# A change to a kernel

A Trainium2 kernel in Tile. Each change is traced through the code before it is run; then its result is given, and at the end why.

## The inputs

From the reference program:

~~~python
D_MODEL = 1024
BATCH = 1
SEQ = 128
DEPTH = 2
DEC_BATCH = 1
DEC_SEQ = 512
PAST_LEN = 128
GRID_W = 64
N_MOD = 9
D_FF = 2816
EPS = 1e-6
POOL_GROUPS = 4
POOL_GW = 64
POOL_W = POOL_GROUPS * POOL_GW
POOL_WINDOWS = (2, 4, 8, 16)
SGU_GROUPS = 4
SGU_GW = 64
SGU_W = SGU_GROUPS * SGU_GW
CHUNK = 128
MLA_HEADS = 8
QK_NOPE = 64
QK_ROPE = 32
V_HEAD = 64
Q_LORA = 256
KV_LORA = 128
MLA_W = MLA_HEADS * V_HEAD
ROPE_THETA = 10000.0
Q_BLOCK = 128
CONV_W = 256
CONV_K = 3
N_BRANCH = 4
IN_WIDTHS = (POOL_W, SGU_W, SGU_W, Q_LORA, KV_LORA, QK_ROPE, CONV_W, CONV_W, CONV_W)
IN_SPLITS = tuple(int(v) for v in np.cumsum(IN_WIDTHS)[:-1])
D_IN = int(sum(IN_WIDTHS))
kernel_name = 'hybrid_diffusion_parallel_mixer_step'
_drawn_inputs = setup_inputs
def setup_inputs(seed: int = 0) -> dict:
    key = jax.random.key(seed)
    ks = iter(jax.random.split(key, 40))
    def nrm(shape, scale):
        return jax.random.normal(next(ks), shape, jnp.float32) * scale
    def gain(shape):
        return 1.0 + nrm(shape, 0.02)
    D, L = D_MODEL, DEPTH
    return {
        'x_prompt': nrm((BATCH, SEQ, D), 1.0),
        'x_sample': nrm((DEC_BATCH, DEC_SEQ, D), 1.0),
        'cache_ckv': nrm((DEC_BATCH, DEPTH, PAST_LEN, KV_LORA), 1.0),
        'cache_krope': nrm((DEC_BATCH, DEPTH, PAST_LEN, QK_ROPE), 1.0),
        'c': nrm((DEC_BATCH, D), 1.0),
        'c_ctx': nrm((D,), 1.0),
        'w_mod': nrm((L, D, N_MOD * D), 0.5 * D ** -0.5),
        'b_mod': nrm((L, N_MOD * D), 0.01),
        'g_pre': gain((L, 3, D)),
        'g_post': gain((L, 3, D)),
        'w_ffn_gu': nrm((L, 2, D, 2 * D_FF), D ** -0.5),
        'w_ffn_dn': nrm((L, 2, D_FF, D), D_FF ** -0.5),
        'w_in': nrm((L, D, D_IN), D ** -0.5),
        'w_pool': nrm((L, POOL_GROUPS, POOL_GW, POOL_GW), POOL_GW ** -0.5),
        'pool_scale': gain((L, POOL_W)),
        'g_sgu': gain((L, SGU_W)),
        'w_sgu': nrm((L, SGU_GROUPS, CHUNK, CHUNK), CHUNK ** -0.5),
        'b_sgu': 1.0 + nrm((L, SGU_GROUPS, CHUNK), 0.01),
        'g_q': gain((L, Q_LORA)),
        'w_uq': nrm((L, Q_LORA, MLA_HEADS * (QK_NOPE + QK_ROPE)), Q_LORA ** -0.5),
        'g_kv': gain((L, KV_LORA)),
        'w_ukv': nrm((L, KV_LORA, MLA_HEADS * (QK_NOPE + V_HEAD)), KV_LORA ** -0.5),
        'conv_w': nrm((L, CONV_K, CONV_W), CONV_K ** -0.5),
        'w_br_pool': nrm((L, POOL_W, D), POOL_W ** -0.5),
        'w_br_sgu': nrm((L, SGU_W, D), SGU_W ** -0.5),
        'w_br_mla': nrm((L, MLA_W, D), MLA_W ** -0.5),
        'w_br_conv': nrm((L, CONV_W, D), CONV_W ** -0.5),
        'w_gate': nrm((L, D, N_BRANCH * D), D ** -0.5),
        'b_gate': nrm((L, N_BRANCH * D), 0.01),
        'w_o': nrm((L, D, D), D ** -0.5),
    }
def setup_inputs(seed=0):
    import zlib
    import numpy as np
    out = dict(_drawn_inputs(seed))
    spreads = {}
    factors = {'cache_ckv': 8.0,
     'cache_krope': 8.0,
     'b_mod': 2.977,
     'g_post': 5.329,
     'pool_scale': 8.0,
     'g_sgu': 8.0,
     'b_sgu': 8.0,
     'g_q': 8.0,
     'g_kv': 2.87,
     'b_gate': 8.0}
    for name, (base, spread) in spreads.items():
        noise = np.random.default_rng([zlib.crc32(name.encode()), seed]).standard_normal(out[name].shape)
        drawn = base * np.exp(spread * noise) if base else spread * noise
        out[name] = __import__('jax').numpy.asarray(drawn.astype(out[name].dtype))
    for name, factor in factors.items():
        out[name] = (out[name] * factor).astype(out[name].dtype)
    return out
~~~

## The kernel

This version passes the check below. Parts that the changes do not touch are left out, as marked.

~~~python
from contextlib import ExitStack
import numpy as np
import concourse.bass as bass
import concourse.tile as tile
from concourse import mybir
from concourse.masks import make_identity
F32 = mybir.dt.float32
F32R = mybir.dt.float32r
BF16 = mybir.dt.bfloat16
I32 = mybir.dt.int32
AF = mybir.ActivationFunctionType
ALU = mybir.AluOpType
AX = mybir.AxisListType
P = 128
DEPTH = 2
D = 1024
KC = 8
# ... lines 18 to 27 left out
PADW = 672
PO, SO = 8, 152
PTW = 5 * 256 + P
WN = 4 * NK + 2 * 1152 + 2 * PTW + T
Z_KV, Z_KR, Z_CQ, Z_ZP, Z_T, Z_C, Z_SQ = 0, T, 2 * T, 4 * T, 4 * T + 2 * PADW, 4 * T + 5 * PADW, 4 * T + 7 * PADW
LN2 = 0.6931471805599453
C_BMOD, C_GPRE, C_GPOST, C_BGATE = 0, 72, 96, 120
C_PSC, C_GSGU, C_GQ, C_GKV, C_CONV = 152, 154, 156, 158, 159
C_N = 165
# ... lines 37 to 44 stand in the diff
        self.n = 0
    def nm(self, s):
        self.n += 1
        return f"{s}_{self.n}"
    def setup(self):
        tc, nc, ctx, a = self.tc, self.nc, self.ctx, self.a
        pool = lambda name, bufs, **kw: ctx.enter_context(tc.tile_pool(name=name, bufs=bufs, **kw))
        self.const = pool("const", 1)
        self.slots = pool("slots", 1)
        self.wp = pool("wp", 3)
        self.tp = pool("tp", 4)
# ... lines 56 to 67 left out
        self.par, self.mod, self.co = [], [], []
        for l in range(DEPTH):
            pt = c.tile([P, C_N], F32, name=f"par{l}")
            nc.scalar.dma_start(pt, a["params"][l])
            self.par.append(pt)
            self.mod.append(c.tile([P, 72, 2], F32, name=f"mod{l}"))
            self.co.append(c.tile([P, 6, KC, 2], F32, name=f"co{l}"))
        self.bg = c.tile([P, DEPTH, 32], F32, name="bg")
        for l in range(DEPTH):
            nc.vector.tensor_scalar_mul(self.bg[:, l, :], self.par[l][:, C_BGATE:C_BGATE + 32], 0.5)
        self.d_sc = self.dram.tile([P, 2, D], F32, name="d_sc")
        self.d_x = self.dram.tile([P, KC, T], F32, name="d_x")
        self.d_acc = self.dram.tile([KC, P, T], F32, name="d_acc")
    def ps(self):
        return self.psum.tile([P, 2, 512], F32, tag="ps", name=self.nm("ps"))
    def t3(self):
        return self.tp.tile([P, HW], F32, tag="t3", name=self.nm("t3"), bufs=5)
    def t6(self):
        return self.tp.tile([P, T], F32, tag="t6", name=self.nm("t6"), bufs=4)
    def s6(self):
        return self.tp.tile([P, T], F32, tag="s6", name=self.nm("s6"), bufs=3)
    def slot(self, s, dt):
        return self.slots.tile([P, KC, T], dt, tag=s, name=self.nm("slot" + s))
    def unit_tile(self, small, w, dt, tag):
        if small:
            return self.sp.tile([P, 256], dt, tag="s" + tag, name=self.nm("s" + tag),
                                bufs=2 if tag == "raw" else 3)[:, :w]
        return self.wp.tile([P, 1024], dt, tag=tag, name=self.nm(tag))[:, :w]
    def advance(self, small, upto):
        nc = self.nc
        st = self.streams[small]
        plan = st["plan"]
        n = st["limit"]
# ... lines 101 to 112 stand in the diff
            lo = self.unit_tile(small, w, F32R, "wl")
# ... lines 114 to 119 stand in the diff
    def step(self, name=None, k=0):
        for _ in range(k):
            next(self.gens[name], None)
    def run(self, tasks):
        small = lambda u: u.shape[-1] <= 256
        self.streams = [dict(plan=[(u, t.lo) for t in tasks for u in t.units if small(u) == k],
                             dma=0, split=0, get=0, raw=[], out=[]) for k in (False, True)]
        for st in self.streams:
            st["limit"] = len(st["plan"])
        self.gens = {}
        self.sp = None
        for t in tasks:
            ws = []
            for u in t.units:
                st = self.streams[small(u)]
                st["get"] += 1
                self.advance(small(u), st["get"])
# ... lines 137 to 143 stand in the diff
                if self.side is not None:
                    next(self.side, None)
    def mm3(self, out, sts, mvs):
        nc = self.nc
        n = len(sts)
        for k in range(n):
            (sh, sl), (mh, ml) = sts[k], mvs[k]
            nc.tensor.matmul(out, sh, mh, start=(k == 0), stop=False)
            nc.tensor.matmul(out, sh, ml, start=False, stop=False)
            nc.tensor.matmul(out, sl, mh, start=False, stop=(k == n - 1))
    def proj(self, ps, w, nk, mv, halves=(0, 1), k0=0, first=True, last=True):
        self.projs([(ps, w)], nk, mv, halves, k0, first, last)
    def projs(self, pw, nk, mv, halves, k0=0, first=True, last=True, hook=None):
# ... lines 157 to 164 stand in the diff
                    for hf in halves:
                        nc.tensor.matmul(ps[:, hf, :HW], st[:, ws], m[:, k0 + k, hf * HW:(hf + 1) * HW],
                                         start=(first and k == 0 and i == 0),
                                         stop=(last and k == nk - 1 and i == 2))
    def rsqrt(self, y, src, v, tmp, scale, v2=lambda t: t):
        nc = self.nc
        k = LN2 * 2.0 ** -23
        nc.scalar.activation(v2(v), src, AF.Identity, bias=self.eps[:], scale=scale)
        nc.scalar.activation(tmp, v.bitcast(I32), AF.Exp, bias=self.rsb[:, 1:2], scale=-k)
        nc.scalar.activation(y, v.bitcast(I32), AF.Exp, bias=self.rsb[:, 0:1], scale=-0.5 * k)
        nc.vector.scalar_tensor_tensor(tmp, tmp, -0.5, v, op0=ALU.mult, op1=ALU.mult)
        nc.vector.scalar_tensor_tensor(y, tmp, 1.5 + 1.67e-4, y, op0=ALU.add, op1=ALU.mult)
        nc.vector.scalar_tensor_tensor(tmp, y, -0.5, v, op0=ALU.mult, op1=ALU.mult)
        nc.vector.tensor_mul(tmp, tmp, y)
        nc.vector.scalar_tensor_tensor(y, tmp, 1.5, y, op0=ALU.add, op1=ALU.mult)
    def rms_r(self, y, ssq, scale):
        nc = self.nc
        n = ssq.shape[-1]
        ps = self.ps()
        for i in range(n // HW):
            nc.tensor.matmul(ps[:, i, :HW], self.ones, ssq[:, i * HW:(i + 1) * HW], start=True, stop=True)
        if n == HW:
            self.rsqrt(y, ps[:, 0, :HW], self.t3(), self.t3(), scale)
        else:
            self.rsqrt(y, ps[:, :, :HW], self.t6(), self.t6(), scale,
                       lambda t: t.rearrange("p (a b) -> p a b", a=2))
    def cond_silu(self):
        nc, a = self.nc, self.a
        sc = self.fp.tile([P, 2, D], F32, tag="sc", name=self.nm("sc"))
        self.sc = sc
# ... lines 195 to 208 stand in the diff
        loads = []
        def load(i):
            if i < len(todo):
                l, s, c = todo[i]
                wm = self.fp.tile([P, D], F32, tag="wm", name=self.nm("wm"), bufs=bufs)
                nc.sync.dma_start(wm, a["w_mod"][l, s * KC + c])
                loads.append(wm)
        for i in range(bufs - 1):
            load(i)
        yield
        for i, (l, s, c) in enumerate(todo):
            load(i + bufs - 1)
            wm = loads.pop(0)
            ch = s * KC + c
            for j in range(2):
                junk = self.fp.tile([P, D], BF16, tag="junk", name=self.nm("junk"), bufs=1)
# ... lines 225 to 247 stand in the diff
        nc = self.nc
        s = slice(hf * HW, (hf + 1) * HW)
        if post is not None:
            l, st = post
            ge = self.co[l][:, 3 + st]
            r1 = self.R[:, s]
            self.rms_r(r1, self.ssq[:, s], 0.25 / D)
            yield
        acc = self.acc[:, s]
        loc = lambda b, e: slice(b - hf * HW, e - hf * HW)
        late = nxt = None
# ... lines 259 to 264 left out
        if post is not None:
            nxt = scaled(self.f, 0, r1)
        for c in range(KC):
            q = nxt
            if post is not None:
                nxt = scaled(self.f, c + 1, r1)
                for (b, e, cd) in self.segs(hf):
                    nc.vector.scalar_tensor_tensor(self.x[:, c, b:e], q[:, loc(b, e)],
                                                   ge[:, c, cd:cd + 1], self.x[:, c, b:e],
                                                   op0=ALU.mult, op1=ALU.add)
            if out is not None:
                nc.sync.dma_start(out[:, c, s], self.x[:, c, s])
            if pre is not None:
                q = acc if c == 0 else (q if q is not None else self.t3())
                nc.scalar.activation(q, self.x[:, c, s], AF.Square)
                if late is not None:
                    nc.vector.tensor_add(acc, acc, late)
                late = q if c else None
            yield
        if pre is None:
            return
        nc.vector.tensor_add(acc, acc, late)
        l, st = pre
        r2 = self.R[:, s]
        self.rms_r(r2, acc, 1.0 / D)
        yield
        if self.hn is None:
            self.hn = (self.slot(self.hs[0], F32R), self.slot(self.hs[1], F32R))
        late = None
        nxt = scaled(self.x, 0, r2)
        for c in range(KC + 1):
            if c < KC:
                h = nxt
                nxt = scaled(self.x, c + 1, r2)
                for (b, e, cd) in self.segs(hf):
                    nc.scalar.activation(h[:, loc(b, e)], h[:, loc(b, e)], AF.Identity,
                                         bias=self.mod[l][:, 3 * st * KC + c, cd:cd + 1],
                                         scale=self.co[l][:, st, c, cd:cd + 1])
                nc.scalar.copy(self.hn[0][:, c, s], h)
            if late is not None:
                k, hk = late
                nc.vector.tensor_sub(self.hn[1][:, k, s], hk, self.hn[0][:, k, s].bitcast(F32))
            late = (c, h) if c < KC else None
            yield
    def evac_branch(self, ps, c, hf, prev):
        nc = self.nc
        s = slice(hf * HW, (hf + 1) * HW)
        if prev:
# ... lines 313 to 321 left out
    def boundary(self, prev, cur, post, pre):
        tasks = []
        def begin():
            prev["tail_begin"]()
            self.ssq, self.acc, self.R = self.s6(), self.s6(), self.s6()
            self.hn = prev["hn"]() if prev["hn"] is not None else None
            for hf in (0, 1):
                self.gens[hf] = self.chain(hf, post, pre, self.a["y"] if pre is None else None)
        def switch():
            prev["end"]()
            if pre is not None:
                self.h = self.hn
                cur["switch"]()
        def finish():
            for _ in self.gens[0]:
                pass
            if cur is not None:
                cur["begin"]()
        fst, snd = 1, 0
        tasks.append(Task("b_begin", begin))
        tail = prev["tail"]
        for mk in tail:
            tasks.append(mk(fst))
        steps = (0, 1, 2, 2, 2, 1, 1, 0, 1, 3, 3, 3) if len(tail) == 12 else (0, 1, 2, 2, 2, 2, 0, 4)
        for mk, n in zip(tail, steps):
            t = mk(snd)
            t.gen = (fst, n)
            tasks.append(t)
        tasks.append(Task("b_switch", switch, gen=(fst, 99)))
        if cur is None:
            tasks.append(Task("b_fin", finish))
            return tasks
        tasks.append(cur["pair"](fst, snd))
        steps = (2, 2, 2, 2, 0, 1, 4, 4) if len(cur["head"]) == 10 else (2, 2, 2, 2, 0, 4)
        for mk, n in zip(cur["head"][2:], steps):
            t = mk(fst)
            t.gen = (snd, n)
            tasks.append(t)
        tasks.append(Task("b_fin", finish))
        for mk in cur["head"]:
            t = mk(snd)
            t.side = cur["side"]
            tasks.append(t)
        return tasks
    def ffn(self, l, st, mod_todo, first=False):
        a, nc = self.a, self.nc
        wg = a["w_gu"][2 * l + st // 2]
        wd = a["w_dn"][2 * l + st // 2]
        S = {}
        def begin():
            self.ph = ExitStack()
            self.fp = self.ph.enter_context(self.tc.tile_pool(name=self.nm("ffn"), bufs=1))
            self.side = None
            if mod_todo:
                self.cond_silu()
                self.side = self.mods(mod_todo)
            S["act"] = None
        def end():
            if self.side is not None:
                for _ in self.side:
                    pass
            self.side = None
            self.ph.close()
        def gate_out(jj, ps, halves):
            t = S["t", jj, halves] = self.t6()
            for v, p in self.views(t, ps, halves):
                nc.scalar.activation(v, p, AF.Tanh, scale=0.5)
                nc.vector.scalar_tensor_tensor(v, v, 1.0, p, op0=ALU.add, op1=ALU.mult)
        def up_out(jj, ps, halves):
            t = S["t", jj, halves]
            for v, p in self.views(t, ps, halves):
                nc.vector.tensor_mul(v, v, p)
            s = slice(halves[0] * HW, (halves[-1] + 1) * HW)
            self.split(S["act"][0][:, jj, s], S["act"][1][:, jj, s], t[:, s])
        def new_act(j):
            if S.get("part") != j:
                S["part"] = j
                S["act"] = [self.fp.tile([P, max(PARTS), T], F32R, tag=f"act{i}", name=self.nm("act"))
                            for i in range(2)]
        def gate(j, jj, halves, side=0):
            def fn(w):
# ... lines 403 to 406 left out
                gate_out(jj, ps, halves)
            return Task("gate", fn, (wg[j, 0],), side)
        def up(j, jj, halves, side=0):
            def fn(w):
                ps = self.ps()
                self.proj(ps, w, KC, self.h, halves)
                up_out(jj, ps, halves)
            return Task("up", fn, (wg[j, 1],), side)
        def pair(hf, snd):
# ... lines 416 to 422 stand in the diff
        nhead = 0 if first else 5
        head = []
        for j in range(nhead):
            head.append(lambda hf, j=j: gate(j, j, (hf,)))
# ... lines 427 to 439 stand in the diff
        for part, nj in enumerate(PARTS):
            for jj in range(nj):
                j = j0 + jj
# ... lines 443 to 449 stand in the diff
                break
            for c in range(KC):
                def dn(w, c=c, part=part, nj=nj):
                    if c == 0 and part == 0:
                        self.f = self.slot(self.fs, F32)
                    ps = self.ps()
# ... lines 456 to 461 left out
                mid.append(Task("down", dn, (wd[c][:, j0 * P:(j0 + nj) * P],), 1))
            j0 += nj
        def dn2(c, hf):
# ... lines 465 to 468 left out
            return Task("down2", fn, (wd[c][:, j0 * P:NJ * P],))
        tail += [lambda hf, c=c: dn2(c, hf) for c in range(KC)]
        return head, pair, mid, tail, begin, end
# ... lines 472 to 474 left out
        hf = halves[0]
        return [(t[:, hf * HW:(hf + 1) * HW], ps[:, hf, :HW])]
    def mixer(self, l):
        a, nc = self.a, self.nc
        par = self.par[l]
# ... lines 480 to 483 left out
        def switch():
            self.ph = ExitStack()
            M["p"] = self.ph.enter_context(self.tc.tile_pool(name=self.nm("mix"), bufs=1))
            self.sp = M["p"]
            self.streams[True]["limit"] = len(self.streams[True]["plan"]) * (l + 1) // DEPTH
            M["Z"] = M["p"].tile([P, WN], F32, tag="W", name=self.nm("Z"))
        def begin():
            pool.dma_start(self.d_x, self.x)
            sa = M["A"] = self.slots.tile([P, KC * T], F32, tag=self.xs, name=self.nm("sa"))
            M["cs"] = sa[:, KC * T - T:]
            pool.dma_start(M["cs"], a["rope"])
            M["att"] = sa[:, 2 * T + P:6 * T + P].rearrange("p (a t) -> p a t", a=4)
            sb = self.slots.tile([P, KC * T], F32R, tag=self.fs, name=self.nm("sb"))
            M["sb"] = sb
            M["cqn"] = [sb[:, i * 2 * T:(i + 1) * 2 * T].rearrange("p (a t) -> p a t", a=2) for i in range(2)]
            o = 4 * T
            M["ckvT"] = [sb[:, o + i * NK:o + (i + 1) * NK] for i in range(2)]
            for b in (0, 3):
                M["br", b] = [M["p"].tile([P, 2, T], F32R, tag=f"br{b}{i}", name=self.nm("br")) for i in range(2)]
            M["ck"], M["kr"] = sa[:, 0:NK], sa[:, NK:2 * NK]
            pool.dma_start(M["ck"][:, TP:TP + 128], a["c_ckv"][l])
            pool.dma_start(M["kr"][64:96, TP:TP + 128], a["c_kr"][l])
        def raw_out(name, o, ps, hf):
# ... lines 507 to 509 left out
            sq = {"ckv": 0, "cq0": T, "cq1": T}.get(name)
            if sq is not None:
# ... lines 512 to 517 left out
                    act.activation(d, ps[:, hf, :HW], AF.Square)
        def in_raw(name, o, hf):
            def fn(w):
                ps = self.ps()
                self.proj(ps, w, KC, self.h, (hf,))
                raw_out(name, o, ps, hf)
            return Task("in_" + name, fn, (iu[name],))
# ... lines 525 to 531 stand in the diff
        def padded(buf, hf):
            if hf == 0:
                return ((slice(PO, PO + TP), slice(0, TP)), (slice(SO, SO + HW - TP), slice(TP, HW)))
            return ((slice(SO + HW - TP, SO + TS), slice(0, HW)),)
        def pads(x):
            pool.memset(x[:, 0:PO], 0.0)
            pool.memset(x[:, PO + TP:SO], 0.0)
# ... lines 539 to 541 left out
        def in_zp(cc, hf):
# ... lines 543 to 550 left out
            return Task("in_zp", fn, (iu[f"zp{cc}"],))
# ... lines 552 to 555 left out
        def norm_kv():
            Z = M["Z"]
            ck = M["ck"]
            r = self.t6()
            self.rms_r(r, Z[:, Z_SQ:Z_SQ + T], 1.0 / 128)
            for d, b, e in ((0, 0, TP), (TP + 128, TP, T)):
                dve.scalar_tensor_tensor(ck[:, d:d + e - b], Z[:, Z_KV + b:Z_KV + e], par[:, C_GKV:C_GKV + 1],
                                         r[:, b:e], op0=ALU.mult, op1=ALU.mult)
            self.split(M["ckvT"][0], M["ckvT"][1], ck)
# ... lines 565 to 568 left out
        def norm_q():
            Z = M["Z"]
            r = self.t6()
            self.rms_r(r, Z[:, Z_SQ + T:Z_SQ + 2 * T], 1.0 / 256)
            for i in range(2):
                n = self.t6()
                dve.scalar_tensor_tensor(n, Z[:, Z_CQ + i * T:Z_CQ + (i + 1) * T], par[:, C_GQ + i:C_GQ + i + 1],
                                         r, op0=ALU.mult, op1=ALU.mult)
                self.split(M["cqn"][0][:, i, :], M["cqn"][1][:, i, :], n)
        def rope(dst, src, segs):
            t1, t2 = self.t6(), self.t6()
            cs = M["cs"]
            if len(src.shape) == 3:
# ... lines 582 to 588 left out
        def pooling(cc):
# ... lines 590 to 599 left out
            lo, hi = PO, PADW - PO
            dve.tensor_mul(ic[0:64, lo:hi], s1[0:64, lo:hi], ic[0:64, lo:hi])
            dve.tensor_mul(ic[64:128, lo:hi], s2[64:128, lo:hi], ic[64:128, lo:hi])
            t = self.t6()
            for o, b, n in ((PO, 0, TP), (SO, TP, TS)):
                dve.tensor_sub(t[:, b:b + n], ic[:, o:o + n], x[:, o:o + n])
            self.split(M["br", 0][0][:, cc, :], M["br", 0][1][:, cc, :], t)
        def pool_out(cc):
            def fn(w):
# ... lines 609 to 611 left out
                t = self.t6()
                dve.tensor_scalar_mul(two(t), ps[:, :, :HW], par[:, C_PSC + cc:C_PSC + cc + 1])
                self.split(d[0][:, 0, :], d[1][:, 0, :], t)
            return Task("pool_out", fn, (a["w_pool"][l],))
        def conv_buf(i):
            return M["Z"][:, Z_C + i * PADW:Z_C + (i + 1) * PADW]
        def in_zc(cc, hf):
            def fn(w):
                hs = (0, 1) if hf is None else (hf,)
# ... lines 621 to 625 left out
            return Task("in_zc", fn, (iu[f"zc{cc}"],))
        def in_zx(cc, hf):
            def fn(w):
                hs = (0, 1) if hf is None else (hf,)
# ... lines 630 to 640 left out
                lo, hi = PO, PADW - PO
# ... lines 642 to 830 left out
        mid = [conv_out(0), Task("pooling", lambda: pooling(0)), Task("norm_kv", norm_kv), in_zc(1, None),
# ... lines 832 to 843 left out
        for n, (hp, e, part) in enumerate(steps):
# ... lines 845 to 848 left out
            if nxt:
                mid.append(a_score(*nxt))
                if nxt[2] == 1 and nxt[1] == 1 and nxt[0] < 3:
                    mid.append(a_k(nxt[0] + 1))
            mid += f[1:]
            mid.append(a_pv(hp, e, part))
            if nxt and nxt[2] == 1 and n + 2 < len(steps):
                mid.append(a_q(*steps[n + 2][:2]))
            if e == 1 and part == 1 and hp < 3:
                mid.append(a_v(hp + 1))
# ... lines 859 to 862 left out
        def att_end():
            W = M["p"].tile([P, WN], F32R, tag="W", name=self.nm("W"))
# ... lines 865 to 867 left out
            for i in range(4):
                self.split(M["br", 2][0][:, i, :], M["br", 2][1][:, i, :], M["att"][:, i, :])
        def in_v(w0, w1):
            A = M["A"]
            v = A[:, 2 * T:2 * T + 1280]
            st = self.tp.tile([P, 4, 8], F32, tag="st", name=self.nm("st"), bufs=1)
            for tl0, n in ((0, 4), (4, 1)):
                ps = self.ps()
                pv = ps.rearrange("p a (b c) -> p (a b) c", c=256)
                for i in range(n):
                    s = slice((tl0 + i) * P, (tl0 + i + 1) * P)
                    ws = [(w[0][:, k * 256:(k + 1) * 256], w[1][:, k * 256:(k + 1) * 256])
                          for w in (w0, w1) for k in range(4)]
                    self.mm3(pv[:, i, :], [(self.h[0][:, k, s], self.h[1][:, k, s]) for k in range(KC)], ws)
# ... lines 882 to 888 left out
            self.split(M["vn"][0], M["vn"][1], v)
        def sgu(w):
            wh, wl = w
            bt = self.t3()[:, :256].rearrange("p (a b) -> p a b", a=2)
            for g in range(4):
                pool.dma_start(bt[64 * (g % 2):64 * (g % 2) + 64, g // 2, :],
                               a["b_sgu"][l, g].partition_broadcast(64))
            vh, vl = M["vn"]
            b = M["A"][:, 4 * T:6 * T]
            p1 = self.ps()
            pv1 = p1.rearrange("p a (b c) -> p (a b) c", c=256)
            for cc in range(2):
                p0 = self.ps()
                pv0 = p0.rearrange("p a (b c) -> p (a b) c", c=256)
                ws = slice(cc * 256, (cc + 1) * 256)
                for i in range(5):
                    o = pv0[:, i, :] if i < 4 else pv1[:, cc, :]
                    vs = slice(i * 256 + cc * P, i * 256 + (cc + 1) * P)
                    self.mm3(o, [(vh[:, vs], vl[:, vs])], [(wh[:, ws], wl[:, ws])])
                for e in range(2):
                    r = slice(64 * e, 64 * e + 64)
                    gs = par[r, C_GSGU + cc:C_GSGU + cc + 1]
                    for src, t0, n in ((pv0[r, 0:4, e * P:(e + 1) * P], 0, 4),
                                       (pv1[r, cc:cc + 1, e * P:(e + 1) * P], 4, 1)):
                        dst = b[r, cc * T + t0 * P:cc * T + (t0 + n) * P].rearrange("p (a b) -> p a b", a=n)
                        dve.scalar_tensor_tensor(dst, src, gs, bt[r, cc:cc + 1, :].to_broadcast([64, n, P]),
                                                 op0=ALU.mult, op1=ALU.add)
            M["br", 1] = [M["p"].tile([P, 2, T], F32R, tag=f"br0{i}", name=self.nm("br")) for i in range(2)]
            for cc in range(2):
                s = slice(cc * T, (cc + 1) * T)
                dve.tensor_mul(b[:, s], b[:, s], M["A"][:, s])
                self.split(M["br", 1][0][:, cc, :], M["br", 1][1][:, cc, :], b[:, s])
        def merge_begin():
            M["mh"] = [self.slot(self.xs, F32R), self.slot(self.fs, F32R)]
            M["acc"] = {}
            load_acc(0)
            load_acc(1)
        mid.append(Task("att_end", att_end))
        mid += [Task("in_u", lambda w: in_u(w, 0), (iu["u0"],)), Task("in_u", lambda w: in_u(w, 1), (iu["u1"],))]
        mid.append(Task("in_v", in_v, (a["w_v"][l, 0], a["w_v"][l, 1])))
        mid.append(gate(0, 1))
        mid.append(Task("sgu", sgu, (a["w_sgu"][l],)))
        mid.append(gate(0, 2))
        mid.append(Task("merge_begin", merge_begin))
        mid += [branch(0, 1), branch(0, 2)]
        for c in range(1, KC):
            mid += [gate(c, 1), branch(c, 1), gate(c, 2), branch(c, 2)]
# ... lines 936 to 941 left out
        def w_o(c, hf):
# ... lines 943 to 946 left out
            return Task("w_o", fn, (a["w_o"][l, c],))
        tail = [lambda hf, c=c: w_o(c, hf) for c in range(KC)]
        def end():
            self.sp = None
            self.ph.close()
        return dict(head=head, pair=pair, mid=mid, tail=tail, switch=switch, begin=begin, tail_begin=tail_begin,
                    end=end, M=M)
    def build(self):
        nc, a = self.nc, self.a
        self.setup()
        self.xs, self.fs, self.hs = "A", "B", ("C", "D")
        self.x = self.slot("A", F32)
# ... lines 959 to 998 stand in the diff
        nop = lambda: None
        tasks = [Task("start", start)]
        prev = None
        for l in range(DEPTH):
            for st in range(3):
                if st == 1:
                    m = self.mixer(l)
                    cur = dict(head=m["head"], pair=m["pair"], mid=m["mid"], tail=m["tail"], switch=m["switch"], begin=m["begin"],
                               tail_begin=m["tail_begin"], side=0, end=m["end"], hn=lambda m=m: m["M"]["mh"])
                else:
# ... lines 1009 to 1017 stand in the diff
        tasks += self.boundary(prev, None, pl, None)
        self.run(tasks)
def body(tc, a):
    with ExitStack() as ctx:
        with tc.manual_schedule():
            Kernel(tc, ctx, a).build()
def _rope_table():
    f32 = np.float32
    rows = TS // 64
    r = np.repeat(np.arange(rows), 64).astype(f32)
    col = np.tile(np.arange(64), rows).astype(f32)
    freqs = (f32(10000.0) ** (-(f32(2.0) * np.arange(8, dtype=f32)) / f32(16))).astype(f32)
    ang = np.stack([r[:, None] * freqs, col[:, None] * freqs], axis=1).astype(f32)
    cos, sin = np.cos(ang).astype(f32), np.sin(ang).astype(f32)
    t = np.zeros((P, T), f32)
# ... lines 1033 to 1039 left out
def _icnt_table():
    t = np.zeros((2, P, PADW), np.float32)
    for g, w in enumerate((2, 4, 8, 16)):
        for o, n in ((PO, TP), (SO, TS)):
            i = np.arange(n)
            cnt = np.clip(i + w - w // 2, 0, n) - np.clip(i - w // 2, 0, n)
            t[g // 2, (g % 2) * 64:(g % 2) * 64 + 64, o:o + n] = (1.0 / cnt).astype(np.float32)
    return t
def _swap32(w):
    return np.concatenate([w[..., 8:16], w[..., 0:8], w[..., 24:32], w[..., 16:24]], axis=-1)
def _units(w, m=P):
    k, n = w.shape
    return w.reshape(k // P, P, n // m, m).transpose(2, 1, 0, 3).reshape(n // m, P, k // P * m)
def _feat(v):
    return v.reshape(-1, P).T
def layout(i):
    i = {k: np.asarray(v) for k, v in i.items()}
    c = np.ascontiguousarray
    o = {}
# ... lines 1059 to 1064 stand in the diff
         _feat(i["pool_scale"][l]), _feat(i["g_sgu"][l]), _feat(i["g_q"][l]), _feat(i["g_kv"][l]),
         _feat(i["conv_w"][l])], axis=1) for l in range(DEPTH)])
    gu = i["w_ffn_gu"].reshape(DEPTH * 2, KC, P, 2, NJ, P)
    o["w_gu"] = gu.transpose(0, 4, 3, 2, 1, 5).reshape(DEPTH * 2, NJ, 2, P, KC * P)
    o["w_dn"] = np.stack([_units(i["w_ffn_dn"][l, s]) for l in range(DEPTH) for s in range(2)])
    w_in = i["w_in"]
    cols = {"zp0": 0, "zp1": 128, "u0": 256, "u1": 384, "cq0": 768, "cq1": 896, "ckv": 1024,
            "zb0": 1184, "zb1": 1312, "zc0": 1440, "zc1": 1568, "zx0": 1696, "zx1": 1824}
    ins = []
    for l in range(DEPTH):
        us = []
        for n in IN_UNITS:
            if n == "kr":
                w = w_in[l][:, 1152:1184]
                w = np.concatenate([np.zeros((D, 64), np.float32), w, _swap32(w)], axis=1)
            else:
                w = w_in[l][:, cols[n]:cols[n] + P]
            us.append(_units(w)[0])
        ins.append(np.stack(us))
    o["w_in"] = np.stack(ins)
    o["w_v"] = np.stack([_units(w_in[l][:, 512:768], 256)[0].reshape(P, 2, 1024).transpose(1, 0, 2)
                         for l in range(DEPTH)])
    pl = np.zeros((DEPTH, P, 2, P), np.float32)
# ... lines 1088 to 1094 left out
    uq = np.concatenate([uq, _swap32(uq[..., 64:96])], axis=-1)
    uq = uq.reshape(DEPTH, 2, P, 4, 2, P).transpose(0, 3, 2, 4, 1, 5).reshape(DEPTH, 4, P, 512)
    ukv = i["w_ukv"].reshape(DEPTH, P, 4, 2, 2, 64).transpose(0, 2, 1, 4, 3, 5).reshape(DEPTH, 4, P, 256)
    o["w_att"] = np.concatenate([uq, ukv], axis=-1)
    o["w_gate"] = np.stack([_units(i["w_gate"][l]).reshape(4, KC, P, KC * P) for l in range(DEPTH)])
    br = np.concatenate([i["w_br_pool"], i["w_br_conv"], i["w_br_sgu"], i["w_br_mla"]], axis=1)
    o["w_br"] = np.stack([_units(br[l]) for l in range(DEPTH)])
    o["w_o"] = np.stack([_units(i["w_o"][l]) for l in range(DEPTH)])
# ... lines 1103 to 1108 left out
def kernel(**inputs):
# ... lines 1110 to 1113 left out
    for name, v in layout(inputs).items():
        arrays["in_" + name] = v
        aps[name] = nc.dram_tensor("in_" + name, v.shape, mybir.dt.from_np(v.dtype), kind="ExternalInput").ap()
    for name, shape in OUTS.items():
        aps[name] = nc.dram_tensor("out_" + name, shape, F32, kind="ExternalOutput").ap()
# ... lines 1119 to 1121 left out
    y = r["out_y"].transpose(1, 0, 2).reshape(D, T).T
    return (np.ascontiguousarray(y[:TP][None]), np.ascontiguousarray(y[TP:][None]),
            np.ascontiguousarray(r["out_s_ckv"].transpose(0, 2, 1)[None]),
            np.ascontiguousarray(r["out_s_kr"].transpose(0, 2, 1)[None]))
~~~

## The check

Each version is built for the chip and then run in the instruction-level simulator with its race detector on. The run must end, and the outputs must be finite and agree with the reference within bounds. A version can fail by a data race, a semaphore race, a deadlock, NaN or inf, wrong values, a read of memory that it has not written, or a refusal by the build. The simulator fills memory that was never written with NaN and refuses most reads of bytes that still belong to an earlier tile. Tile gives a tile its slot at its first write; tiles of one tag take their slots in the order in which the code first writes them, while other ready work may be reordered; a deadlock over slots is found when the kernel is built.

## Change 1, to the kernel above

~~~diff
--- before.py
+++ after.py
@@ -37,8 +37,8 @@
 IN_UNITS = ("ckv", "kr", "cq0", "cq1", "zp0", "zp1", "zc0", "zx0", "zb0",
             "zc1", "zx1", "zb1", "u0", "u1")
 class Task:
-    def __init__(self, name, fn, units=(), side=0, gen=(None, 0), lo="v"):
-        self.name, self.fn, self.units, self.side, self.gen, self.lo = name, fn, units, side, gen, lo
+    def __init__(self, name, fn, units=(), side=0, gen=(None, 0), lo="v", ahead=2):
+        self.name, self.fn, self.units, self.side, self.gen, self.lo, self.ahead = name, fn, units, side, gen, lo, ahead
 class Kernel:
     def __init__(self, tc, ctx, a):
         self.tc, self.nc, self.ctx, self.a = tc, tc.nc, ctx, a
@@ -101,12 +101,7 @@
         if small and self.sp is None:
             return
         while st["split"] < min(n, upto):
-            while st["dma"] < min(n, st["split"] + (2 if small else 3)):
-                ap = plan[st["dma"]][0]
-                r = self.unit_tile(small, ap.shape[-1], F32, "raw")
-                nc.sync.dma_start(r, ap)
-                st["raw"].append(r)
-                st["dma"] += 1
+            self.fetch(small)
             r = st["raw"].pop(0)
             w = r.shape[-1]
             h = self.unit_tile(small, w, F32R, "wh")
@@ -114,6 +109,14 @@
             self.split(h, lo, r, nc.gpsimd if plan[st["split"]][1] == "g" else nc.vector)
             st["out"].append((h, lo))
             st["split"] += 1
+    def fetch(self, small):
+        st = self.streams[small]
+        while st["dma"] < min(st["limit"], st["split"] + (2 if small else 3)):
+            ap = st["plan"][st["dma"]][0]
+            r = self.unit_tile(small, ap.shape[-1], F32, "raw")
+            self.nc.sync.dma_start(r, ap)
+            st["raw"].append(r)
+            st["dma"] += 1
     def split(self, h, lo, src, eng=None):
         self.nc.scalar.copy(h, src)
         (eng or self.nc.vector).tensor_sub(lo, src, h.bitcast(F32))
@@ -137,7 +140,7 @@
                 ws.append(st["out"].pop(0))
             if t.units:
                 for k in (True, False):
-                    self.advance(k, self.streams[k]["get"] + 2)
+                    self.advance(k, self.streams[k]["get"] + t.ahead)
             self.step(*t.gen)
             t.fn(*ws)
             for _ in range(t.side):
@@ -157,8 +160,8 @@
         mh, ml = mv
         nc = self.nc
         for k in range(nk):
-            if hook is not None and k == nk // 2:
-                hook()
+            if hook is not None:
+                hook(k)
             ws = slice(k * P, (k + 1) * P)
             for ps, (wh, wl) in pw:
                 for i, (st, m) in enumerate(((wh, mh), (wl, mh), (wh, ml))):
@@ -195,14 +198,14 @@
         if self.sc_ready:
             nc.sync.dma_start(sc, self.d_sc)
             return
+        nc.sync.dma_start(sc, a["cond"].partition_broadcast(P))
         for j in range(2):
-            nc.sync.dma_start(sc[:, j, :], a["cond"][j].partition_broadcast(P))
-        th = self.fp.tile([P, 2 * D], F32, tag="th", name="th", bufs=1)
-        th = th.rearrange("p (a b) -> p a b", a=2)
-        for j in range(2):
-            nc.scalar.activation(th[:, j, :], sc[:, j, :], AF.Tanh, scale=0.5)
-            nc.vector.scalar_tensor_tensor(sc[:, j, :], th[:, j, :], 1.0, sc[:, j, :], op0=ALU.add, op1=ALU.mult)
-        nc.gpsimd.dma_start(self.d_sc, sc)
+            for i in range(2):
+                s = sc[:, j, i * 512:(i + 1) * 512]
+                t = self.t6()[:, :512]
+                nc.scalar.activation(t, s, AF.Tanh, scale=0.5)
+                nc.vector.scalar_tensor_tensor(s, t, 1.0, s, op0=ALU.add, op1=ALU.mult)
+        nc.sync.dma_start(self.d_sc, sc)
         self.sc_ready = True
     def mods(self, todo, bufs=2):
         nc, a = self.nc, self.a
@@ -225,23 +228,24 @@
                 nc.vector.tensor_tensor_reduce(
                     junk, wm, self.sc[:, j, :], 0.5, self.par[l][:, C_BMOD + ch:C_BMOD + ch + 1],
                     ALU.mult, ALU.add, self.mod[l][:, ch, j:j + 1])
-            if s % 3 == 1:
-                self.pre_gain(l, s, c, c + 1)
-            elif s % 3 == 2 and c == KC - 1:
-                self.post_gain(l, s)
+            if c == KC - 1:
+                self.section_done(l, s)
             yield
-    def pre_gain(self, l, s, c, e):
-        st = s // 3
-        for j in range(2):
-            self.nc.vector.scalar_tensor_tensor(
-                self.co[l][:, st, c:e, j], self.mod[l][:, s * KC + c:s * KC + e, j], 1.0,
-                self.par[l][:, C_GPRE + st * KC + c:C_GPRE + st * KC + e], op0=ALU.add, op1=ALU.mult)
-    def post_gain(self, l, s):
-        st = s // 3
-        for j in range(2):
-            self.nc.vector.scalar_tensor_tensor(
-                self.co[l][:, 3 + st, :, j], self.mod[l][:, s * KC:(s + 1) * KC, j], 0.5 if st == 1 else 0.25,
-                self.par[l][:, C_GPOST + st * KC:C_GPOST + (st + 1) * KC], op0=ALU.mult, op1=ALU.mult)
+    def section_done(self, l, s):
+        nc = self.nc
+        which, st = s % 3, s // 3
+        m = self.mod[l][:, s * KC:(s + 1) * KC, :]
+        if which == 1:
+            g = self.par[l][:, C_GPRE + st * KC:C_GPRE + (st + 1) * KC]
+            for j in range(2):
+                nc.vector.scalar_tensor_tensor(self.co[l][:, st, :, j], m[:, :, j], 1.0, g,
+                                               op0=ALU.add, op1=ALU.mult)
+        elif which == 2:
+            g = self.par[l][:, C_GPOST + st * KC:C_GPOST + (st + 1) * KC]
+            for j in range(2):
+                nc.vector.scalar_tensor_tensor(self.co[l][:, 3 + st, :, j], m[:, :, j],
+                                               0.5 if st == 1 else 0.25, g,
+                                               op0=ALU.mult, op1=ALU.mult)
     def segs(self, hf):
         return ((0, TP, 0), (TP, HW, 1)) if hf == 0 else ((HW, T, 1),)
     def chain(self, hf, post=None, pre=None, out=None):
@@ -416,7 +420,7 @@
             def fn(w0, w1):
                 new_act(0)
                 p0, p1 = self.ps(), self.ps()
-                self.projs([(p0, w0), (p1, w1)], KC, self.h, (hf,), hook=lambda: self.step(snd, 1))
+                self.projs([(p0, w0), (p1, w1)], KC, self.h, (hf,), hook=lambda k: self.step(snd, k == KC // 2))
                 gate_out(0, p0, (hf,))
                 up_out(0, p1, (hf,))
             return Task("pair", fn, (wg[0, 0], wg[0, 1]))
@@ -427,13 +431,17 @@
             head.append(lambda hf, j=j: up(j, j, (hf,)))
         mid = []
         if first:
-            def pair_fn(w0, w1):
+            def first_fn(*ws):
+                p = [self.ps() for _ in ws]
+                self.projs(list(zip(p, ws)), KC, self.h, (0, 1), hook=self.first_hook)
+                self.st.close()
+                begin()
                 new_act(0)
-                p0, p1 = self.ps(), self.ps()
-                self.projs([(p0, w0), (p1, w1)], KC, self.h, (0, 1))
-                gate_out(0, p0, (0, 1))
-                up_out(0, p1, (0, 1))
-            mid.append(Task("pair", pair_fn, (wg[0, 0], wg[0, 1])))
+                gate_out(0, p[0], (0, 1))
+                up_out(0, p[1], (0, 1))
+                gate_out(1, p[2], (0, 1))
+            mid.append(Task("first", first_fn, (wg[0, 0], wg[0, 1], wg[1, 0]), ahead=0))
+            mid.append(up(1, 1, (0, 1), 1))
         tail = []
         ntail = 2
         j0 = 0
@@ -443,7 +451,7 @@
                 if j >= NJ - ntail:
                     tail.append(lambda hf, j=j, jj=jj: gate(j, jj, (hf,)))
                     tail.append(lambda hf, j=j, jj=jj: up(j, jj, (hf,)))
-                elif j >= max(nhead, 1):
+                elif j >= (2 if first else nhead):
                     mid.append(gate(j, jj, (0, 1), 1))
                     mid.append(up(j, jj, (0, 1), 1))
             if part == len(PARTS) - 1:
@@ -525,7 +533,7 @@
         def pair(hf, snd):
             def fn(w0, w1):
                 p0, p1 = self.ps(), self.ps()
-                self.projs([(p0, w0), (p1, w1)], KC, self.h, (hf,), hook=lambda: self.step(snd, 1))
+                self.projs([(p0, w0), (p1, w1)], KC, self.h, (hf,), hook=lambda k: self.step(snd, k == KC // 2))
                 raw_out("ckv", Z_KV, p0, hf)
                 raw_out("kr", Z_KR, p1, hf)
             return Task("pair", fn, (iu["ckv"], iu["kr"]))
@@ -959,40 +967,61 @@
         self.sc_ready = False
         self.side = None
         def start():
-            ph = ExitStack()
-            self.fp = ph.enter_context(self.tc.tile_pool(name="st", bufs=1))
-            self.cond_silu()
+            self.st = ExitStack()
+            sp = self.fp = self.st.enter_context(self.tc.tile_pool(name="st", bufs=1))
+            cf = sp.tile([P, KC, 2], F32, name="cf")
+            nc.sync.dma_start(cf, a["cond_f"])
             for c in range(KC):
-                nc.scalar.dma_start(self.x[:, c, :], a["x"][:, c, :])
-            mods = self.mods([(0, s, c) for c in range(KC) for s in (1, 0)], 8)
-            next(mods)
-            self.advance(False, 0)
+                nc.sync.dma_start(self.x[:, c, :], a["x"][:, c, :])
+            loads = []
+            def load(c):
+                for s in (1, 0):
+                    wm = sp.tile([P, KC, P], F32, tag="wm", name=self.nm("wm"), bufs=8)
+                    nc.sync.dma_start(wm, a["w_mod0"][s * KC + c].rearrange("p (k m) -> p k m", m=P))
+                    loads.append(wm)
+            for c in range(3):
+                load(c)
+                if c == 1:
+                    self.fetch(False)
+            th = sp.tile([P, KC, 2], F32, name="th")
+            nc.scalar.activation(th, cf, AF.Tanh, scale=0.5)
+            nc.vector.tensor_scalar(th, th, 1.0, 0.5, op0=ALU.add, op1=ALU.mult)
+            nc.vector.tensor_mul(cf, cf, th)
+            b1 = sp.tile([P, KC], F32, name="b1")
+            nc.vector.tensor_scalar_add(b1, self.par[0][:, C_BMOD + KC:C_BMOD + 2 * KC], 1.0)
             acc, r = self.s6(), self.s6()
-            late = None
             for c in range(KC):
                 q = acc if c == 0 else self.t6()
                 nc.scalar.activation(q, self.x[:, c, :], AF.Square)
                 if c:
-                    nc.gpsimd.tensor_add(acc, acc, q)
-            for _ in range(4):
-                next(mods)
+                    nc.vector.tensor_add(acc, acc, q)
             self.rms_r(r, acc, 1.0 / D)
             self.h = (self.slot("C", F32R), self.slot("D", F32R))
-            for c in range(KC):
+            pm = self.ps()
+            def mod(c):
+                for i in range(2):
+                    wm = loads.pop(0)
+                    for k in range(KC):
+                        nc.tensor.matmul(pm[:, 0, 4 * c + 2 * i:4 * c + 2 * i + 2], wm[:, k, :], cf[:, k, :],
+                                         start=(k == 0), stop=(k == KC - 1))
+                nc.vector.tensor_scalar(self.co[0][:, 0, c, :], pm[:, 0, 4 * c:4 * c + 2], b1[:, c:c + 1],
+                                        self.par[0][:, C_GPRE + c:C_GPRE + c + 1], op0=ALU.add, op1=ALU.mult)
+                nc.vector.tensor_scalar_add(self.mod[0][:, c, :], pm[:, 0, 4 * c + 2:4 * c + 4],
+                                            self.par[0][:, C_BMOD + c:C_BMOD + c + 1])
                 h = self.t6()
                 nc.gpsimd.tensor_mul(h, self.x[:, c, :], r)
-                if c >= 2:
-                    next(mods)
-                    next(mods)
                 for b, e, cd in ((0, TP, 0), (TP, T, 1)):
                     nc.scalar.activation(h[:, b:e], h[:, b:e], AF.Identity, bias=self.mod[0][:, c, cd:cd + 1],
                                          scale=self.co[0][:, 0, c, cd:cd + 1])
                 self.split(self.h[0][:, c, :], self.h[1][:, c, :], h)
-                if c == 2:
-                    self.advance(False, 2)
-            for _ in mods:
-                pass
-            ph.close()
+            def hook(k):
+                if k + 4 < KC:
+                    load(k + 4)
+                if k + 1 < KC:
+                    mod(k + 1)
+            load(3)
+            mod(0)
+            self.first_hook = hook
         sec = lambda l, r: [(l, s, c) for s in r for c in range(KC)]
         todo = {(0, 0): sec(0, range(2, 8)), (0, 2): sec(0, (8,)) + sec(1, range(0, 5)), (1, 0): sec(1, range(5, 9)),
                 (1, 2): []}
@@ -1009,9 +1038,7 @@
                     head, pair, mid, tail, begin, end = self.ffn(l, st, todo[l, st], prev is None)
                     cur = dict(head=head, pair=pair, mid=mid, tail=tail, switch=begin, begin=nop, tail_begin=nop, end=end, side=1,
                                hn=None)
-                if prev is None:
-                    tasks.append(Task("begin", cur["switch"]))
-                else:
+                if prev is not None:
                     tasks += self.boundary(prev, cur, pl, (l, st))
                 tasks += cur["mid"]
                 prev, pl = cur, (l, st)
@@ -1059,6 +1086,8 @@
     x = np.concatenate([i["x_prompt"][0], i["x_sample"][0]], axis=0)
     o["x"] = x.T.reshape(KC, P, T).transpose(1, 0, 2)
     o["cond"] = np.stack([i["c_ctx"], i["c"][0]])
+    o["cond_f"] = np.stack([_feat(v) for v in o["cond"]], axis=-1)
+    o["w_mod0"] = _units(i["w_mod"][0][:, :2 * D])
     o["w_mod"] = i["w_mod"].transpose(0, 2, 1).reshape(DEPTH, 72, P, D)
     o["params"] = np.stack([np.concatenate(
         [_feat(i["b_mod"][l]), _feat(i["g_pre"][l]), _feat(i["g_post"][l]), _feat(i["b_gate"][l]),
~~~

### Trace

1. Hunks, in order.
- `Task` gains `ahead=2`.
- `advance` hands its DMA loop to `fetch` (tag `raw`).
- `run` uses `t.ahead`.
- `projs` calls `hook(k)` on every k.
- `cond_silu` loads `cond` in one DMA and uses four `t6` pieces. The `d_sc` store moves to sync.
- `pre_gain`/`post_gain` become `section_done`, run at `c == KC - 1`.
- Both `pair` functions get hooks taking `k`.
- The first FFN gets `first_fn` with three units and three PSUM tiles, then `up(1, 1, ...)`. The mid loop starts at j = 2.
- `start` computes sections 0 and 1 of layer 0 on TensorE into `pm`, with eight `wm` buffers.
- The "begin" task goes.
- `layout` adds `cond_f` and `w_mod0`.

2. `ahead` and `fetch`. `plan`, `split` and `limit` are unchanged. `start` calls `self.fetch(False)` with split = 0, so three raw tiles are loaded into three `wp` slots. In "first", unit 0 finds dma = 3, not below 0+3, so it splits and split becomes 1. Unit 1 fetches raw index 3 into the slot that split 0 has just read, and unit 2 fetches index 4. Do three `wh`/`wl` pairs fit? `wp` has bufs 3, and `ahead=0` makes the closing `advance` request exactly 3, so no fourth pair is asked for before `first_fn` has traced its reads. The next task, `up(1)`, asks for the fourth pair after them. Closed by `ahead=0`.

3. Hooks. `self.step(snd, k == KC // 2)` passes a bool to `range(k)`: `range(False)` runs nothing and `range(True)` once. With nk = 8 the step falls at k = 4, as `nk // 2` did. Equivalent.

4. Layout. `_feat(v)` turns [1024] into [128, 8], and stacking on the last axis gives [128, 8, 2], the shape of `cf`. Column 0 is `c_ctx`, matching segment (0, TP, 0). `_units` on [1024, 2048] gives [16, 128, 1024], row chunk major inside the row. So `wm[:, k, m]` is W[k*128+p, ch*128+m], with ch = 8+c for s = 1 and c for s = 0. As the stationary operand it has the contraction on partitions, and `cf[:, k, :]` holds the same rows. The output is [128, 2], correctly oriented.

5. Arithmetic. `th` becomes (tanh(x/2)+1)*0.5 and `cf*th` is silu(x). The old path held twice silu and scaled by 0.5, so the values agree. `load` appends s = 1 and then s = 0; `mod` pops them as i = 0 and i = 1, at columns 4c and 4c+2. `co` is (pm + bmod[8+c] + 1)*gpre[c], and `mod` is pm + bmod[c]. This equals the removed `pre_gain` for s = 1 and the old shift. The scalars are [P, 1] fp32, and each op takes one PSUM tensor input. Legal for VectorE.

6. `wm` slots. `load(0..2)` and `load(3)` fill all eight buffers before `mod(0)` pops the first two. Hook 0 does `load(4)`, reusing buffers read by `mod(0)`, which is already traced, and then `mod(1)`. Hook 3 does `load(7)`, reusing those of `mod(3)`, traced in hook 2. Hooks 4 to 6 load nothing and run `mod(5..7)`; hook 7 does neither. All sixteen tiles are popped. On the sync queue raw 3 and raw 4 precede `load(4)`. They wait for splits 0 and 1, queued behind `mod(0)`, whose weights were issued earlier. No backward wait is found.

7. PSUM groups in `pm`. Each 8-matmul group starts with `start=(k == 0)` in bank 0 of `pm`. Does the i = 1 start damage i = 0? The Trainium skill's PSUM page says `first_mm` clears written bits over the bank, not data, and only a group still open is harmed. Each group ends at k = 7 before the next starts, so its data stays readable. The projection groups stay open across hooks but live in other tiles' banks. VectorE reads columns of `pm` while TensorE goes on to the next columns of that bank, and the page makes same-bank overlap an error; Tile serialises same-bank accesses of two engines within a tensor. Closed.

8. PSUM slots. A `ps` tile is two banks, and PSUM has eight, so four fit. Peak live tiles: `pm` (until `mod(7)`) plus three in `first_fn`, which is four. The `rms_r` tile is finished by `rsqrt` before `r` is used, so its slot serves the last projection tile. Does the pool have four buffers? The line creating `psum` is left out; with fewer than four, this region would deadlock at build. The printed lines fit the full capacity and do not settle it.

9. Read of `h`. Chunk k of `projs` reads `self.h[0/1][:, k, ...]`. `mod(0)` is in `start`, and hook k emits `mod(k+1)` before chunk k, so at k = 0 chunk 0 is written, at k = 4 chunks 0 to 5, and at k = 7 all eight. Each `mod` writes `co` and `mod` before its activations read them. Closed.

10. `t6` (four buffers) and `s6` (three). In `start`, `q` rotates, `rsqrt` holds two and each `mod` one. `cond_silu` uses four in turn, each finished by its own `scalar_tensor_tensor`. Then `gate_out(0)` takes one, released by `up_out(0)`, and `gate_out(1)` one, held until `up(1)`. `acc` and `r` are two of the three `s6`. No cycle.

11. Pools. `self.st.close()` comes after the last traced read of `wm` and `cf`, and `begin()` opens the FFN pool afterwards, so the stack order holds. The st pool has 8 × 4 KiB plus small tiles, below the former `sc`, `th`, `wm` and `junk`. The `sc` DMA may land on bytes of the old pool; it waits for `mod(7)`, and nothing before that needs it. `begin` also sets `self.side` before `up(1)` steps it. `sc_ready` is still False there, so `sc` is computed and `d_sc` written before the later FFN reads it.

12. `first_fn` keys. `gate_out(1, p[2], (0, 1))` writes `S["t", 1, (0, 1)]`, and `up(1, 1, (0, 1), 1)` reads that key. `new_act(0)` runs after `begin` has reset `S["act"]`. The loop continues at j = 2, so no unit is doubled or skipped.

13. `section_done` now delays gain writes to the eighth chunk. Is any gain read before? The first FFN has todo s = 2..7 of layer 0. Its mid has `up(1)`, then 36 gate/up tasks for j = 2..19, so at least 37 side steps. The first only primes the generator, leaving 36 items, so s = 2..5 (32 items) are complete before the boundary. The chain needs post s = 2 and pre s = 3, 4. Closed. For (0, 2), s = 8 comes first, then layer 1 s = 0, 1, all within 24 items; for (1, 0) the wanted s = 2 was in the previous todo. `end` drains the rest.

14. New operands. `a["cond"].partition_broadcast(P)` gives [P, 2, D], matching `sc`; a repeating source is allowed by the skill's DMA page. `wm` and `cf` are both fp32 operands. `acc` moves to VectorE with matching fp32 shapes.

15. Weighing. No traced line yields a fault. The riskiest new access is the use of four PSUM tiles at once, with `h` chunks written inside an open projection. The order is closed by `mod(k + 1)` preceding chunk k, the slots by a capacity of four tiles, subject to the unprinted pool size. A slot deadlock is the leading alternative. The forecast is a pass.

Verdict before the run: it passes the check (chance of passing: 82 in 100).

### Result

The version passed the check.

## Why change 1 passed

A near version deadlocked:

~~~text
DeadlockException: Deadlock detected!
Tile t6_58_439 (needed by I-440, InstTensorTensor from kernel.py::1007) is waiting for a slot of tag 't6' of pool 'tp' (bufs=4); all of that tag's slots are held by t6_48_259, t6_51_305, t6_54_351, t6_57_397.
Tile wh_38_224 (needed by I-226, InstTensorCopy from kernel.py::118) is waiting for a slot of tag 'wh' of pool 'wp' (bufs=3); all of that tag's slots are held by wh_29_206, wh_32_212, wh_35_218.
Tile raw_40_228 (needed by I-229, InstDMACopy from kernel.py::107) is waiting for a slot of tag 'raw' of pool 'wp' (bufs=3); all of that tag's slots are held by raw_31_210, raw_34_216, raw_37_222.
[cut]
~~~

From that version to this one (the hunks that bear on the fault; 3 others are left out):

~~~diff
--- before.py
+++ after.py
@@ -38,6 +38,6 @@
             "zc1", "zx1", "zb1", "u0", "u1")
 class Task:
-    def __init__(self, name, fn, units=(), side=0, gen=(None, 0), lo="v"):
-        self.name, self.fn, self.units, self.side, self.gen, self.lo = name, fn, units, side, gen, lo
+    def __init__(self, name, fn, units=(), side=0, gen=(None, 0), lo="v", ahead=2):
+        self.name, self.fn, self.units, self.side, self.gen, self.lo, self.ahead = name, fn, units, side, gen, lo, ahead
 class Kernel:
     def __init__(self, tc, ctx, a):
@@ -138,5 +141,5 @@
             if t.units:
                 for k in (True, False):
-                    self.advance(k, self.streams[k]["get"] + 2)
+                    self.advance(k, self.streams[k]["get"] + t.ahead)
             self.step(*t.gen)
             t.fn(*ws)
@@ -438,5 +441,5 @@
                 up_out(0, p[1], (0, 1))
                 gate_out(1, p[2], (0, 1))
-            mid.append(Task("first", first_fn, (wg[0, 0], wg[0, 1], wg[1, 0])))
+            mid.append(Task("first", first_fn, (wg[0, 0], wg[0, 1], wg[1, 0]), ahead=0))
             mid.append(up(1, 1, (0, 1), 1))
         tail = []
~~~

The easiest place to break was the split of weight units ahead of the first projection. `Task("first", ...)` consumes three units, and tag `wh` has three slots. The matmuls that free those slots are traced only inside `first_fn`, interleaved with the hooks. `ahead=0` makes `self.advance(k, self.streams[k]["get"] + t.ahead)` ask for 3 splits, so no fourth pair precedes `first_fn`.

The near version asked for 3 + 2 = 5. Its fourth split issued `self.nc.scalar.copy(h, src)` for `wh_38_224`, waiting on `wh_29_206`, `wh_32_212` and `wh_35_218`. Those stay held until the projection has read all eight chunks of `self.h`. The ScalarE work writing chunks 1 to 7 comes after that copy on the same queue, so it never runs.

Recounting the printed names, `t6_48_259` to `t6_57_397` fit `mod(1)` to `mod(4)`, and `t6_58_439` fits `mod(5)`. `raw_40_228` waits likewise: `raw_31_210` fits the fourth unit, whose reader is the blocked copy.

The rule, from the message and code: where the written order of an engine is kept, as `tc.manual_schedule()` does here, a first write that waits for a slot must not precede, on that engine's queue, work that the freeing of that slot depends on. The skill's PSUM page states strict FIFO for ScalarE. `fetch` alone leaves the split count unchanged.

On a chip. No chip run of this version is shown, and a pass in the simulator leaves that open.

The trace in hindsight. The forecast was right, and step 2 decided it: three pairs in three slots, closed by `ahead=0`. It did not spell out the ScalarE queue cycle that a fourth pair would create. Recounts agree: 16 `wm` tiles in eight buffers, at least 37 side steps giving at least 36 items, and four live PSUM tiles.

Step 8 rested on the left-out `psum` line; the pass settles that this allocation completes at build. Step 15 ranked that doubt as riskiest, while the near version's message points to the split-ahead in step 2.

To carry over. When a task consumes as many prefetched tiles as its tag has slots and its own hooks issue work on the prefetching engine, count the splits issued before the task's reads. A further one can block the queue that must produce the task's other operand.
